# A change to a kernel

A Trainium2 kernel in raw Bass. Each change is traced through the code before it is run; then its result is given, and at the end why.

## The inputs

From the reference program:

~~~python
D_MODEL = 1024
BATCH = 1
SEQ = 128
DEPTH = 2
DEC_BATCH = 1
DEC_SEQ = 512
PAST_LEN = 256
GRID_W = 64
EPS = 1e-6
ROPE_THETA = 10000.0
BLOCK = 128
N_BRANCH = 3
A_HEADS = 8
A_NOPE = 64
A_ROPE = 32
A_QK = A_NOPE + A_ROPE
A_V = 64
Q_LORA = 384
KV_LORA = 256
B_GROUPS = 8
B_WIDTH = 512
B_CHUNK = 128
C_HEADS = 8
C_KV_HEADS = 2
C_GROUP = C_HEADS // C_KV_HEADS
C_HEAD_DIM = 64
WINDOW = 128
P_HEADS = 8
N_KEYS = 128
N_EXPERTS = N_KEYS * N_KEYS
P_QDIM = 256
P_TOPK = 16
TOKEN_BLOCK = 128
IN_SIZES = (Q_LORA, KV_LORA, A_ROPE, 2 * B_WIDTH, C_HEADS * C_HEAD_DIM,
            C_KV_HEADS * C_HEAD_DIM, C_KV_HEADS * C_HEAD_DIM, N_BRANCH * D_MODEL)
IN_DIM = sum(IN_SIZES)
IN_OFFSETS = tuple(sum(IN_SIZES[:i + 1]) for i in range(len(IN_SIZES) - 1))
kernel_name = 'hybrid_diffusion_prefix_trunk_step'
~~~

The reference program's inputs, by name, type and shape:

~~~text
x_prompt: float32 [1, 128, 1024]
x_sample: float32 [1, 512, 1024]
c: float32 [1, 1024]
cache_mla_ckv: float32 [1, 2, 256, 256]
cache_mla_krope: float32 [1, 2, 256, 32]
cache_swa_k: float32 [1, 2, 256, 2, 64]
cache_swa_v: float32 [1, 2, 256, 2, 64]
c_ctx: float32 [1024]
w_mod: float32 [2, 1024, 6144]
b_mod: float32 [2, 6144]
g_attn_norm: float32 [2, 1024]
w_in: float32 [2, 1024, 5536]
g_q_lora: float32 [2, 384]
w_uq: float32 [2, 384, 768]
g_kv_lora: float32 [2, 256]
w_ukv: float32 [2, 256, 1024]
g_qk_a_q: float32 [2, 96]
g_qk_a_k: float32 [2, 96]
w_o_a: float32 [2, 512, 1024]
g_v_b: float32 [2, 512]
w_s_b: float32 [2, 8, 128, 128]
b_s_b: float32 [2, 8, 128]
w_o_b: float32 [2, 512, 1024]
g_qk_c_q: float32 [2, 64]
g_qk_c_k: float32 [2, 64]
sink_c: float32 [2, 8]
w_o_c: float32 [2, 512, 1024]
w_out: float32 [2, 1024, 1024]
g_ffn_norm: float32 [2, 1024]
w_pq: float32 [2, 1024, 2048]
peer_keys: float32 [2, 8, 2, 128, 128]
peer_u: float32 [2, 16384, 1024]
peer_v: float32 [2, 16384, 1024]
~~~

## The kernel

This version passes the check below. Parts that the changes do not touch are left out, as marked.

~~~python
from contextlib import ExitStack
import concourse.bass as bass
from concourse import mybir
ALU = mybir.AluOpType
ACT = mybir.ActivationFunctionType
AX = mybir.AxisListType
F32 = mybir.dt.float32
U32 = mybir.dt.uint32
P = 128
D = 1024
L = 2
NT = 5
NKT = NT + 2
DK = D // P
EPS = 1e-6
H = 8
NOPE, ROPE, AQK = 64, 32, 96
QL, KVL = 384, 256
CD, CKV = 64, 2
TOPK = 16
NEXP = 128 * 128
SLOTS = H * TOPK
NEG = -1e30
LOW = -3.0e38
GELU_A = 0.7978845608028654
GELU_B = 0.044715
GAINS = {}
# ... lines 28 to 31 left out
NG = _at
UNIT = 2048
UNITS = ([(("mod", b, k), 2048) for b in range(12) for k in range(2)]
# ... lines 35 to 46 left out
UNO = {}
# ... lines 48 to 51 left out
WTOTAL = _at
NU = 3
TILES = (0, 1, 2, 3, 4)
CTX = (5, 6)
def key_tiles(t):
    return [0] if t == 0 else [1, 2, 3, 4, 5, 6]
def window_tiles(t):
    return [0] if t == 0 else [5, 6] + [k for k in (t - 1, t, t + 1) if 1 <= k <= 4]
def unit_tiles(t, m):
    return window_tiles(t) if m else key_tiles(t)
# ... lines 62 to 96 left out
def attention(l):
# ... lines 98 to 100 left out
    for u in range(n + 2):
        if u < n:
            s += [("s", l) + units[u]]
        if 1 <= u <= n:
            s += [("PT", l) + units[u - 1]]
        if u % H == 5 and u + 3 < n:
            s += [("qT", l) + units[u + 3][:2]]
        if u >= 2:
            t, m, h = units[u - 2]
            s += [("O", l, t, m, h)]
            if h == H - 1:
                s += [("om", l, t, m)]
            if m == 0 and h == 1 and t:
                s += [("oT", l, t - 1, 0), ("oT", l, t - 1, 1)]
    return s + [("oT", l, NT - 1, 0), ("oT", l, NT - 1, 1), ("rows2", l), ("keys", l), ("g2", l, 0)]
def turn(l, t, u, alone):
    s = [("tk2", l, t, u, j) for j in range(6)]
    return s + ([("tkx", l, t, u), ("tkg", l, t, u)] if alone else [])
def merge(l, gid):
    tiles = GROUPS[gid]
# ... lines 121 to 127 left out
    for j, t in enumerate(tiles):
        s += [("o", l, t, 1), ("n2", l, t)]
        s += [("hT2", l, tiles[j - 1])] if j else []
    return s + [("hT2", l, tiles[-1])]
def route(l, gid, early=None):
    s = []
    for q in range(17):
        s += [("pq", l, gid, q)] if q < 16 else []
        if q:
            s += [("sc", l, gid, q - 1)] + [("tk1", l, gid, q - 1, j) for j in range(len(GROUPS[gid]))]
        if q and q % 4 == 0 and early is not None:
            s += turn(l, early, q // 4 - 1, True)
    return s
def choose(l, t):
    return [i for u in range(4) for i in turn(l, t, u, False)] + [("tkx", l, t, 0), ("tkg", l, t, 0)]
GROUPS = {0: (0, 1, 2), 1: (3, 4)}
LAST_GROUP = max(GROUPS)
GROUP_OF = {t: g for g, ts in GROUPS.items() for t in ts}
def mod_items(l):
    s = []
    for c in range(6):
        s += [("bmod", l, c), ("mod", l, 2 * c), ("mod", l, 2 * c + 1), ("modst", l, c)]
    return s
ETILES = [(l, t) for l in range(L) for t in range(NT)]
def pieces(items):
    s = []
    for i in items:
        n = {"g": 4, "o": 4, "p": 2, "pq": 4}.get(i[0], 1)
        s += [("part", i, j, n) for j in range(n - 1)] + [i]
    return s
def cost(item):
    k = item[0]
    if k == "part":
        k, n = item[1][0], len(GROUPS[item[1][2]]) if item[1][0] == "pq" else 1
    else:
        n = len(GROUPS[item[2]]) if k in ("pq", "sc") else 1
    return {"mod": 7.0, "hT2": 1.2, "g": 1.76, "p": 1.76, "mT": 1.2, "o": 1.76, "pq": .5 * n, "sc": .25 * n,
            "n2": 3.0, "tk2": 1.5, "tk1": 1.0}.get(k, 0.1)
class Line:
    def __init__(self):
        self.points = []
    def put(self, at, items):
        self.points += [(at, i) for i in items]
    def spread(self, a, b, items):
        total = sum(cost(i) for i in items)
        at = 0.0
        for i in items:
            at += cost(i)
            self.points.append((a + (b - a) * at / total, i))
    def slots(self, l):
        n = l * NT * SLOTS
        for s in range(NT * SLOTS):
            self.put(s, [("E", n + s)])
            self.put(s + .4, [("Ea", n + s)])
            self.put(s + LAG, [("Emm", n + s)])
        for t in range(NT):
            end = (t + 1) * SLOTS - 1 + LAG
            self.put(end + .1, [("ea", l, t), ("ex", l, t)])
            after = [("sw", l, t, 0), ("sw", l, t, 1), ("ew", l, t)] + ([("g2", l, 1)] if t == 0 else []) + ([("y", t)] if l == L - 1 else [])
            self.put(end + 2.1, after)
    def items(self):
        return [i for _, i in sorted(self.points, key=lambda p: p[0])]
LAG = 1.6
# ... lines 191 to 211 left out
ITEMS = schedule()
PLACE = {it: i for i, it in enumerate(ITEMS)}
assert len(PLACE) == len(ITEMS)
NUMBER = {}
# ... lines 216 to 219 left out
ONE = ("mod", "kv", "cq", "ukv", "u", "uq", "v", "vm", "qc", "kc", "g", "p", "o", "ckvT", "cqT", "kcT", "sc", "pq", "sw")
PAIR = ("hT1", "hT2", "kaT", "mT", "qT", "s", "PT", "oT")
BANK, BEFORE, ACC_BEFORE = {}, {}, {}
# ... lines 223 to 225 left out
def _take(it, bank, n):
    BANK[it] = 512 * bank
    BEFORE[it] = sorted({h for b in range(bank, bank + n) for h in _held[b]})
    for b in range(bank, bank + n):
        _held[b] = (("om",) + it[1:4] if it[0] == "O" else it,)
        _used[b] = max(PLACE[it], PLACE.get(("part", it, 0, 2), 0), PLACE.get(("part", it, 0, 4), 0))
for _it in ITEMS:
    _k = _it[0]
    if _k == "part" and _it[2] == 0:
        _it, _k = _it[1], _it[1][0]
    elif _it in BANK or _k == "part":
        continue
    if _k == "Emm" and _it[1] % (NT * SLOTS) == 0:
        _open = True
        ACC_BEFORE[_it[1]] = sorted({h for b in range(4) for h in _held[b]})
    elif _k == "ew" and _it[2] == NT - 1:
        _open = False
        for _b in range(4):
# ... lines 244 to 251 left out
HEADS = [it for it in ITEMS if it[0] == "s"]
WIDTH = {"n1": (1, D), "ckvN": (1, KVL), "cqN": (1, QL), "kaN": (H, AQK), "qaN": (H, AQK), "vN": (1, 512), "kcN": (CKV, CD), "qcN": (H, CD)}
STAT = {}
NSTAT = 0
_n = 0
for _it in ITEMS:
    if _it[0] == "sqr":
        if _it[1:] == (_it[1], "n1", 0):
            NSTAT = 0
# ... lines 261 to 263 left out
MERGED_BEFORE = {}
# ... lines 265 to 292 left out
LOADS = []
LOAD_NO = {}
FINAL_ITEM = {}
# ... lines 296 to 303 left out
NEXT_LOADS, SPACE, TURN = {}, [], []
_lying = [None] * NU
_turns = [0] * NU
for _n, _b in enumerate(LOADS):
    _r = min(range(NU), key=lambda r: -1 if _lying[r] is None else PLACE[FINAL_ITEM[_lying[r]]])
    if _lying[_r] is not None:
        NEXT_LOADS.setdefault(FINAL_ITEM[_lying[_r]], []).append(_n)
    _lying[_r] = _b
# ... lines 312 to 314 left out
NSLOT = len(ETILES) * SLOTS
NBUF = 9
BUF = []
# ... lines 318 to 322 left out
SAME, TURN_OF = {}, {}
_at = {}
for _n, _b in enumerate(BUF):
    SAME[_n], _k = _at.get(_b, (None, 0))
    _at[_b] = (_n, _k + 1)
    TURN_OF[_n] = _k + 1
FIRST_IN = {(l, b): min(n for n in range(NSLOT) if BUF[n] == b and ETILES[n // SLOTS][0] == l) for l in range(L) for b in range(NBUF)}
FINAL_IN = {(l, b): max(n for n in range(NSLOT) if BUF[n] == b and ETILES[n // SLOTS][0] == l) for l in range(L) for b in range(NBUF)}
for _e, (_l, _t) in enumerate(ETILES):
    if _e >= 2:
        assert PLACE[("tk2", _l, _t, 0, 0)] > PLACE[("Emm", SLOTS * (_e - 1) - 1)]
    assert PLACE[("tkg", _l, _t, 0)] < PLACE[("E", SLOTS * _e)]
    if _t == 0:
        for _u in range(4):
            assert PLACE[("tkg", _l, _t, _u)] < PLACE[("E", SLOTS * _e + 32 * _u)]
def build(nc, ins, outs):
    with ExitStack() as ctx:
        sb = lambda n, s, d=F32: ctx.enter_context(nc.sbuf_tensor(n, s, d))
        semaphore = lambda n: ctx.enter_context(nc.semaphore(n))
# ... lines 342 to 349 left out
        bs = sb("bs", [P, H])
        cond = sb("cond", [P, DK, 2])
        csig = sb("csig", [P, DK * 2])
        ss = sb("ss", [P, NSTAT])
        rstd = sb("rstd", [P, NSTAT])
# ... lines 355 to 361 left out
        W0, HT0, R0 = NT * 1792, NT * 1792 + NU * UNIT, NT * 1792 + NU * UNIT + NT * D
        arena = sb("arena", [P, R0 + 22928])
        ar = lambda a, n: arena[:, a:a + n]
        at = lambda a, n: ar(R0 + a, n)
        zt = lambda t: ar(1792 * t, 1792)
        wring = [ar(W0 + r * UNIT, UNIT) for r in range(NU)]
        hT = lambda t: ar(HT0 + D * t, D).rearrange("p (k n) -> p k n", k=DK)
        hT_of = lambda ts: ar(HT0 + D * ts[0], D * len(ts)).rearrange("p (t k n) -> p t k n", t=len(ts), k=DK)
        kaT = arena[0:AQK, R0:R0 + 7168].rearrange("p (h t) -> p h t", h=H)
        va = lambda k: at(7168 + 512 * k, 512)
        kcT = arena[0:CD, R0 + 10752:R0 + 12544].rearrange("p (g t) -> p g t", g=CKV)
        vc = lambda k: at(12544 + P * k, P)
        scale1 = [at(12288 + D * c, D) for c in range(2)]
        shift1 = [at(14336 + D * c, D) for c in range(2)]
        grow1 = at(16384, D)
        scr = lambda a, n: at(17408 - 720 + a, n)
        hbuf = lambda t: scr(720 + D * (t % 2), D)
        z0 = lambda t: scr(288 * t, 288)
        kr_ctx = scr(1440, 64)
        ckvT_ctx = scr(1504, 512).rearrange("p (k t) -> p k t", k=2)
        zq = lambda t: scr(2016 + QL * t, QL)
        kbuf = lambda k: scr(3936 + 768 * (k % 2), 768)
        latT = lambda t: scr(5472 + QL * (t % 2), QL)
        vb = lambda t: scr(512 * t, 512)
        kcb = lambda t: scr(2560 + P * t, P)
        modrow = lambda c: arena[0:2, 1792 * (c % 2):1792 * (c % 2) + D]
        otok = scr(0, D)
        pb = lambda j: scr(1024 + 776 * (j % 2), 776)
        ptb = lambda j: scr(2576 + 768 * (j % 2), 768)
        qTb = lambda m: scr(4112 + D * m, D)
        oT = lambda t: zt(t)[:, 0:1536].rearrange("p (k n) -> p k n", k=12)
        merged = lambda t: at(8192 + D * GROUPS[GROUP_OF[t]].index(t), D)
        sg = lambda j: at(11264 + 512 * (j % 2), 512)
        rows2 = [[at((0 if c == 0 else 12288) + D * j, D) for j in range(3)] for c in range(2)]
        keys = at(15360, 2048).rearrange("p (q n) -> p q n", q=16)
        pqb = lambda q: at(17408 + QL * (q % 2), QL)
        scb = lambda q: at(18176 + QL * (q % 2), QL)
        cand = at(18944, 512)
        g2 = at(19456, D)
        cross = at(20480, D)
        diag = [at(21504 + P * r, P) for r in range(4)]
        index = [at(22016 + P * r, P).bitcast(U32) for r in range(2)]
        gate = [at(22272 + P * r, P) for r in range(2)]
        h2 = lambda t: zt(t)[:, 0:D]
        top_v = lambda t: zt(t)[:, 1024:1280]
        top_i = lambda t: zt(t)[:, 1280:1536].bitcast(U32)
        ring = [at(2048 * r, 2048) for r in range(4)] + [front[:, 0:2048], ar(HT0, 2048), ar(HT0 + 2048, 2048), at(8192, 2048), at(10240, 2048)]
        tmpk = [sq[:, 256 * r:256 * (r + 1)] for r in range(2)]
        _e = [R0 + 22528]
        def take(n):
            _e[0] += n
            return arena[:, _e[0] - n:_e[0]]
        i16f = take(64)
        cv = take(32)
        ci = take(32).bitcast(U32)
        cab = take(64).bitcast(U32)
        cabf = take(64)
        sel = take(64)
        esum = take(8)
        dots, gel, wts = (take(16) for _ in range(3))
        assert _e[0] <= R0 + 22928
        ps = ctx.enter_context(nc.psum_tensor("ps", [P, 8, 512], F32))
        acc = [ps[:, 2 * h:2 * h + 2, :].rearrange("p a n -> p (a n)") for h in range(2)]
        fps = ps[:, :, :].rearrange("p a n -> p (a n)")
        def psum(item):
            a = BANK[item]
            return fps[:, a:a + (D if item[0] in PAIR else 512)]
        modd = [nc.dram_tensor(f"mod_rows{l}", [2, 6144], F32, kind="Internal").ap() for l in range(L)]
        full_sem = {k: semaphore(f"full_{k}") for k in ONE + PAIR + ("O",)}
        ready_sem = {k: semaphore(f"ready_{k}") for k in ONE + PAIR + (
            "consts", "ex", "ew", "n1", "ckvN", "cqN", "kaN", "qaN", "vN", "kcN", "qcN", "om", "n2", "tk1", "tk2", "tkx", "tkg", "ea")}
        full = lambda *item: (full_sem[item[0]], NUMBER[item])
        ready = lambda *item: (ready_sem[item[0]], NUMBER[item])
        x_in, const_in, consts_in, cond_in = semaphore("x_in"), semaphore("const_in"), semaphore("consts_in"), semaphore("cond_in")
        cond_sig, cond_ready, const_ready = semaphore("cond_sig"), semaphore("cond_ready"), semaphore("const_ready")
        w_land = [semaphore(f"w_land{b}") for b in range(NU)]
        bmod_in, mod_stored = semaphore("bmod_in"), [semaphore(f"mod_stored{b}") for b in range(2)]
        rows1_in, rows2_in, g2_in = semaphore("rows1_in"), semaphore("rows2_in"), semaphore("g2_in")
        ctx_in, keys_in = semaphore("ctx_in"), semaphore("keys_in")
        sums_ready, mean_ready, root_ready = semaphore("sums_ready"), semaphore("mean_ready"), semaphore("root_ready")
        latents_stored, kv_stored, y_stored = semaphore("latents_stored"), semaphore("kv_stored"), semaphore("y_stored")
        max_ready = semaphore("max_ready")
        ob_ready = semaphore("ob_ready")
        merge_ready = semaphore("merge_ready")
        row_land = [semaphore(f"row_land{b}") for b in range(NBUF)]
        dot_done, masks_in = semaphore("dot_done"), semaphore("masks_in")
        diag_done, slot_used, acc_free = semaphore("diag_done"), semaphore("slot_used"), semaphore("acc_free")
        def block_in(b):
            return wring[SPACE[LOAD_NO[b]]][:, 0:UNO[b[2]][2]]
        def h2_of_slot(n):
            return h2(ETILES[n // SLOTS][1])
        block = ctx.enter_context(nc.Block())
        @block.sync
        def _(sp):
            def load(n):
                l, _, name = LOADS[n]
                _, at, size = UNO[name]
                src = ins["weights"][l:l + 1, at:at + P * size].rearrange("a (p n) -> (a p) n", p=P)
                sp.dma_start(wring[SPACE[n]][:, 0:size], src).then_inc(w_land[SPACE[n]], 16)
            row = lambda name, l: ins[name][l:l + 1]
            to_all = lambda r: r.partition_broadcast(P).rearrange("p a n -> p (a n)")
            for item in ITEMS:
                kind = item[0]
                l = item[1] if len(item) > 1 else None
                if kind == "start":
                    sp.dma_start(cond[:], ins["cond"]).then_inc(cond_in, 16)
                    for n in range(NU):
                        load(n)
                    sp.dma_start(ident[:], ins["ident"]).then_inc(const_in, 16)
                    sp.dma_start(mask, ins["mask"]).then_inc(masks_in, 16)
                    sp.dma_start(rope, ins["rope"]).then_inc(masks_in, 16)
                    for t in range(NT):
                        src = ins["x_prompt"][0] if t == 0 else ins["x_sample"][0, (t - 1) * P:t * P, :]
                        sp.dma_start(x[:, t, :], src).then_inc(x_in, 16)
                elif kind == "consts":
                    if l:
                        sp.wait_ge(slot_used, FINAL_IN[0, 4] + 1)
                        sp.dma_start(mask, ins["mask"]).then_inc(masks_in, 16)
                        sp.dma_start(rope, ins["rope"]).then_inc(masks_in, 16)
                    sp.dma_start(gains, to_all(row("gains", l))).then_inc(consts_in, 16)
                    sp.dma_start(bs[:], row("b_s", l).rearrange("a p n -> (a p) n")).then_inc(consts_in, 16)
                elif kind == "bmod":
                    c = item[2]
                    n = l * 6 + c
                    if n >= 2:
                        sp.wait_ge(mod_stored[n % 2], 16 * (n // 2))
                    if l and c < 2:
                        sp.wait_ge(dot_done, 2 * SLOTS)
                    src = row("b_mod", l)[:, c * D:(c + 1) * D].partition_broadcast(2).rearrange("p a n -> p (a n)")
                    sp.dma_start(modrow(c), src).then_inc(bmod_in, 16)
                elif kind == "modst":
                    c = item[2]
                    sp.wait_ge(*ready("mod", l, 2 * c + 1))
                    sp.dma_start(modd[l][:, c * D:(c + 1) * D], modrow(c)).then_inc(mod_stored[c % 2], 16)
                elif kind == "rows1":
                    for e in range(2):
                        sp.wait_ge(mod_stored[e], 16 * (3 * l + 1))
                    if l:
                        sp.wait_ge(*ready("n2", 0, NT - 1))
                        sp.wait_ge(*full("sc", 0, LAST_GROUP, 15))
                    for dst, k in ((scale1, 1), (shift1, 0)):
                        for c in range(2):
                            sp.dma_start(dst[c], to_all(modd[l][c:c + 1, k * D:(k + 1) * D])).then_inc(rows1_in, 16)
                    sp.dma_start(grow1, to_all(row("g_norm", l)[:, 0:D])).then_inc(rows1_in, 16)
                elif kind == "rows2":
                    for e in range(2):
                        sp.wait_ge(mod_stored[e], 16 * (3 * l + 3))
                    sp.wait_ge(*ready("oT", l, NT - 1, 1))
                    for j, k in enumerate((2, 4, 3)):
                        for c in range(2):
                            sp.dma_start(rows2[c][j], to_all(modd[l][c:c + 1, k * D:(k + 1) * D])).then_inc(rows2_in, 16)
                    sp.dma_start(cross, to_all(row("g_norm", l)[:, D:2 * D])).then_inc(rows2_in, 16)
                elif kind == "g2":
                    c = item[2]
                    if c:
                        sp.wait_ge(*ready("ew", l, 0))
                    sp.dma_start(g2, to_all(modd[l][c:c + 1, 5 * D:6 * D])).then_inc(g2_in, 16)
                elif kind == "outlat":
                    sp.wait_ge(*ready("ckvN", l, 0))
                    sp.dma_start(outs["new_mla_ckv"][0, l], z0(0)[:, 0:KVL]).then_inc(latents_stored, 16)
                    sp.dma_start(outs["new_mla_krope"][0, l], z0(0)[:, KVL:288]).then_inc(latents_stored, 16)
                elif kind == "outkv":
                    sp.wait_ge(*ready("kcN", l, 0))
                    sp.dma_start(outs["new_swa_k"][0, l].rearrange("p g n -> p (g n)"), kcb(0)).then_inc(kv_stored, 16)
                    sp.dma_start(outs["new_swa_v"][0, l].rearrange("p g n -> p (g n)"), vc(0)).then_inc(kv_stored, 16)
                elif kind == "ctx":
                    sp.wait_ge(*ready("hT1", l, NT - 1))
                    sp.dma_start(ckvT_ctx, row("ctx_ckvT", l).rearrange("a p k t -> (a p) k t")).then_inc(ctx_in, 16)
                    sp.dma_start(kr_ctx, row("ctx_kr", l).rearrange("a p n -> (a p) n")).then_inc(ctx_in, 16)
                    sp.dma_start(kcT[:, :, NT * P:], row("ctx_kT", l).rearrange("a p g t -> (a p) g t")).then_inc(ctx_in, 16)
                    sp.dma_start(at(12544 + NT * P, 2 * P).rearrange("p (t n) -> p t n", t=2), row("ctx_v", l).rearrange("a p t n -> (a p) t n")).then_inc(ctx_in, 16)
                elif kind == "keys":
                    sp.dma_start(keys, row("keysT", l).rearrange("a p q n -> (a p) q n")).then_inc(keys_in, 16)
                elif kind == "y":
                    t = item[1]
# ... lines 537 to 546 left out
        def _(pool):
# ... lines 548 to 550 left out
            for item in ITEMS:
                if item[0] == "sqr":
                    number, a = STAT[item[1:]]
                    cols, width = WIDTH[item[2]]
                    pool.wait_ge(sums_ready, number)
                    nc.gpsimd.tensor_scalar(ss[:, a:a + cols], ss[:, a:a + cols], 1.0 / width, EPS, ALU.mult, ALU.add).then_inc(mean_ready, 1)
                    pool.wait_ge(mean_ready, number)
                    nc.gpsimd.tensor_tensor(rstd[:, a:a + cols], ss[:, a:a + cols], mhalf[:].to_broadcast([P, cols]), ALU.pow).then_inc(root_ready, 1)
                elif item[0] == "qT" and item[2:] == (0, 0):
                    l = item[1]
                    for n in range(l * NT * SLOTS, (l + 1) * NT * SLOTS):
                        t, slot = n // SLOTS % NT, n % SLOTS
                        if slot % 32 == 0:
                            pool.wait_ge(*ready("tk2", l, t, slot // 32, 5))
                        if n == FIRST_IN[l, BUF[n]] and BUF[n] == 4:
                            pool.wait_ge(*ready("oT", l, NT - 1, 1))
                        if SAME[n] is not None:
                            pool.wait_ge(slot_used, SAME[n] + 1)
                        if n == FIRST_IN[l, BUF[n]] and BUF[n] == 5:
                            pool.wait_ge(*full("pq", l, GROUP_OF[1], 15))
                        if n == FIRST_IN[l, BUF[n]] and BUF[n] in (6, 7, 8):
                            pool.wait_ge(*full("pq", l, LAST_GROUP, 15))
                        pool.indirect_dma_start(
                            out=ring[BUF[n]], out_offset=None, in_=ins["experts"],
                            in_offset=bass.IndirectOffsetOnAxis(ap=index[n // SLOTS % 2][:, slot:slot + 1], axis=0)
                        ).then_inc(row_land[BUF[n]], 16)
        @block.tensor
        def _(pe):
            MM = nc.tensor.matmul
            TR = nc.tensor.transpose
            landed = set()
            def weight(b):
                if b not in landed:
                    landed.add(b)
                    n = LOAD_NO[b]
                    pe.wait_ge(w_land[SPACE[n]], 16 * TURN[n])
                return block_in(b)
            def project(dst, lhs, blocks, cols, steps):
                for k in steps:
                    w = weight(blocks[k // 4]).rearrange("p (k n) -> p k n", k=4)
                    last = MM(dst[:, 0:cols], lhs[:, k, :], w[:, k % 4, :], start=k == 0, stop=k == DK - 1)
                return last
            pe.wait_ge(cond_ready, 1)
            for item in ITEMS:
                if item[0] == "part":
                    _, item, piece, count = item
                else:
                    count = {"g": 4, "o": 4, "p": 2, "pq": 4}.get(item[0], 1) if (("part", item, 0, 2) in PLACE or ("part", item, 0, 4) in PLACE) else 1
                    piece = count - 1
                kind = item[0]
                l = item[1] if len(item) > 1 else None
                if item in BANK:
                    if piece == 0:
                        for before in BEFORE[item]:
                            pe.wait_ge(*ready(*before))
                    dst = psum(item)
                done = lambda op: op.then_inc(full_sem[kind], 1) if piece == count - 1 else op
                steps = lambda n: range(piece * n // count, (piece + 1) * n // count)
                blocks = blocks_of(item)
                if kind == "mod":
                    for k in range(DK):
                        w = weight(blocks[k // 4]).rearrange("p (k n) -> p k n", k=4)
                        last = MM(dst[0:2, :], cond[:, k, :], w[:, k % 4, :], start=k == 0, stop=k == DK - 1)
                    done(last)
                elif kind == "hT1":
                    t = item[2]
                    if t == 0 and l == 0:
                        pe.wait_ge(const_in, 16)
                    pe.wait_ge(*ready("n1", l, t))
                    for k in range(DK):
                        last = TR(dst[:, k * P:(k + 1) * P], hbuf(t)[:, k * P:(k + 1) * P], ident[:])
                    done(last)
                elif kind == "hT2":
                    t = item[2]
                    pe.wait_ge(*ready("n2", l, t))
                    for k in range(DK):
                        last = TR(dst[:, k * P:(k + 1) * P], h2(t)[:, k * P:(k + 1) * P], ident[:])
                    done(last)
                elif kind in ("kv", "cq", "u", "v", "qc", "kc"):
                    t = item[2]
                    if kind == "kv":
                        pe.wait_ge(*ready("hT1", l, t))
                    cols = {"kv": 288, "cq": QL, "kc": 256}.get(kind, 512)
                    done(project(dst, hT(t), blocks, cols, steps(DK)))
                elif kind == "ckvT":
                    t = item[2]
# ... lines 637 to 640 left out
                elif kind == "ukv":
                    k0, half = item[2:]
                    if k0 in CTX:
                        pe.wait_ge(ctx_in, 64 * (l + 1))
# ... lines 645 to 649 left out
                    for k in range(2):
                        last = MM(dst, src[:, k, :], w[:, k, half * 512:(half + 1) * 512], start=k == 0, stop=k == 1)
                    done(last)
                elif kind == "kaT":
# ... lines 654 to 664 left out
                elif kind == "uq":
                    t, half = item[2:]
                    pe.wait_ge(*ready("cqT", l, t))
                    w = weight(blocks[0]).rearrange("p (k n) -> p k n", k=3)
                    for k in range(3):
                        last = MM(dst[:, 0:384], latT(t)[:, k * P:(k + 1) * P], w[:, k, :], start=k == 0, stop=k == 2)
                    done(last)
                elif kind == "vm":
# ... lines 673 to 675 left out
                    for g in range(H):
                        last = MM(dst[:, g * 64:(g + 1) * 64], w[:, g, :], vb(t)[:, g * 64:(g + 1) * 64], start=True, stop=True)
                    done(last)
                elif kind == "kcT":
# ... lines 680 to 695 left out
                elif kind == "s":
# ... lines 697 to 712 left out
                    while c < len(ks):
                        n = 1
                        while c + n < len(ks) and ks[c + n] == ks[c] + n and (c + n) % 4:
                            n += 1
                        masks = [(c + d, int(ks[c + d] > t)) for d in range(n) if m and t and ks[c + d] < 5 and ks[c + d] != t]
                        last = MM(dst[:, c * P:(c + n) * P], q, run[:, g, ks[c] * P:(ks[c] + n) * P], start=True, stop=not masks)
                        for e, (pos, side) in enumerate(masks):
                            last = MM(dst[:, pos * P:(pos + 1) * P], ident[:], mask[:, side, :], start=False, stop=e == len(masks) - 1)
                        c += n
                    if m:
# ... lines 723 to 821 left out
        def _(act):
            A = nc.scalar.activation
            act.wait_ge(cond_in, 16)
            A(csig[:], cond[:].rearrange("p k s -> p (k s)"), ACT.Tanh, scale=0.5).then_inc(cond_sig, 1)
            for item in ITEMS:
                kind = item[0]
# ... lines 828 to 926 left out
                elif kind == "ex":
                    t = item[2]
                    e = l * NT + t
                    act.wait_ge(slot_used, SLOTS * (e + 1))
                    if e:
                        act.wait_ge(*full("sw", *ETILES[e - 1], 1))
                    A(cross[0:64, :], acc[1][0:64, :], ACT.Copy)
                    out(A(cross[64:128, :], acc[0][64:128, :], ACT.Copy))
                elif kind == "Ea":
                    n = item[1]
                    c, s = n % 16, n % SLOTS
                    act.wait_ge(dot_done, n + 1)
                    A(gel[:, c:c + 1], dots[:, c:c + 1], ACT.Gelu_apprx_tanh)
                    act.drain()
                    A(wts[:, c:c + 1], gel[:, c:c + 1], ACT.Copy, scale=gate[n // SLOTS % 2][:, s:s + 1])
                    act.drain()
                    if n >= 4:
# ... lines 944 to 946 left out
        def _(dve):
            V = nc.vector
            TT, TS, STT = V.tensor_tensor, V.tensor_scalar, V.scalar_tensor_tensor
            V.memset(iota[:], 0.0)
            dve.drain()
            for w in (1, 2, 4, 8):
                TS(iota[:, w:2 * w], iota[:, 0:w], float(w), None, ALU.add)
                dve.drain()
            dve.wait_ge(cond_sig, 1)
            cflat = cond[:].rearrange("p k s -> p (k s)")
            STT(csig[:], csig[:], 1.0, cflat, ALU.add, ALU.mult)
            dve.drain()
            TS(cflat, csig[:], 0.5, None, ALU.mult).then_inc(cond_ready, 1)
            def gain(name, heads):
                a, n = GAINS[name]
                return gains[:, a:a + n].unsqueeze(1).to_broadcast([P, heads, n])
            def root():
                a, y, t = s1[:], r1[:], t1[:]
                TS(a, a, 1.0 / D, EPS, ALU.mult, ALU.add)
                dve.drain()
                TS(t.bitcast(U32), a.bitcast(U32), 1, None, ALU.logical_shift_right)
                dve.drain()
                TS(y.bitcast(U32), t.bitcast(U32), -1.0, 1597463007.0, ALU.mult, ALU.add)
                dve.drain()
                for _ in range(3):
                    STT(t, y, y, a, ALU.mult, ALU.mult)
                    dve.drain()
                    TS(t, t, -0.5, 1.5, ALU.mult, ALU.add)
                    dve.drain()
                    TT(y, y, t, ALU.mult)
                    dve.drain()
            def head_norm(src3, heads, n, gname, r):
                TT(src3, src3, r.unsqueeze(2).to_broadcast([P, heads, n]), ALU.mult)
                dve.drain()
                TT(src3, src3, gain(gname, heads), ALU.mult)
                dve.drain()
            def rotate(src3, heads, half, tile, at):
                c = rope[:, tile - 1, at:at + half].unsqueeze(1).to_broadcast([P, heads, half])
                s = rope[:, tile - 1, at + half:at + 2 * half].unsqueeze(1).to_broadcast([P, heads, half])
                a, b = src3[:, :, 0:half], src3[:, :, half:2 * half]
                t = sq[:, 0:2 * heads * half].rearrange("p (e h n) -> p e h n", e=2, h=heads)
                TT(t[:, 0], a, s, ALU.mult)
                TT(t[:, 1], b, s, ALU.mult)
# ... lines 990 to 993 left out
                TT(a, a, t[:, 1], ALU.subtract)
                TT(b, b, t[:, 0], ALU.add)
                dve.drain()
            def top16(vals, inds, src, tmp):
                V.max(vals[:, 0:8], src)
                dve.drain()
                V.max_index(inds[:, 0:8], vals[:, 0:8], src)
                V.match_replace(tmp, vals[:, 0:8], src, LOW)
                dve.drain()
                V.max(vals[:, 8:16], tmp)
                dve.drain()
                V.max_index(inds[:, 8:16], vals[:, 8:16], tmp)
            heads_of = lambda a, h: a.rearrange("p (h n) -> p h n", h=h)
            wide = [P, 2, 16, 16]
            c4 = cand.rearrange("p (h a b) -> p h a b", h=2, a=16)
            cv3 = cv.rearrange("p (h k) -> p h k", h=2)
            for item in ITEMS:
                kind = item[0]
                l = item[1] if len(item) > 1 else None
                done = lambda op: op.then_inc(ready_sem[kind], 1)
                if kind == "start":
                    dve.wait_ge(const_in, 16)
                    dve.wait_ge(masks_in, 32)
                elif kind == "consts":
                    dve.wait_ge(consts_in, 32 * (l + 1))
                    dve.wait_ge(masks_in, 32 * (l + 1))
                    for name, d in (("qa", AQK), ("qc", CD)):
                        a, n = GAINS[name]
                        last = TS(gains[:, a:a + n], gains[:, a:a + n], float(d) ** -0.5, None, ALU.mult)
                    done(last)
                    dve.drain()
                elif kind == "mod":
                    b = item[2]
                    c = b // 2
                    if b % 2 == 0:
                        dve.wait_ge(bmod_in, 16 * (6 * l + c + 1))
                    dve.wait_ge(*full(*item))
                    row = modrow(c)[:, b % 2 * 512:(b % 2 + 1) * 512]
                    if c == 2:
                        TT(row, psum(item)[0:2, :], row, ALU.add)
                        dve.drain()
                        done(TS(row, row, 0.5, None, ALU.mult))
                    else:
                        done(TT(row, psum(item)[0:2, :], row, ALU.add))
                elif kind == "sqr":
                    what, t = item[2:]
                    a = STAT[item[1:]][1]
                    heads, width = WIDTH[what]
                    if what == "n1":
                        src = x[:, t, :]
                        if (l, t) == (0, 0):
                            dve.wait_ge(x_in, 16 * NT)
                    elif what == "ckvN":
                        dve.wait_ge(*ready("kv", l, t))
                        src = z0(t)[:, 0:KVL]
                    elif what == "cqN":
                        dve.wait_ge(*ready("cq", l, t))
                        src = zq(t)
                    elif what == "vN":
                        dve.wait_ge(*ready("v", l, t))
                        src = vb(t)
                    elif what == "kaN":
                        src = heads_of(kbuf(t), H)
                        if t == CTX[0]:
                            dve.wait_ge(ctx_in, 64 * (l + 1))
# ... lines 1059 to 1071 left out
                    if heads == 1:
                        V.tensor_tensor_reduce(out=sq[:, 0:width], in0=src, in1=src, scale=1.0, scalar=0.0,
                                               op0=ALU.mult, op1=ALU.add, accum_out=ss[:, a:a + 1]).then_inc(sums_ready, 1)
                    else:
                        w3 = heads_of(sq[:, 0:heads * width], heads)
                        TT(w3, src, src, ALU.mult)
                        dve.drain()
                        V.tensor_reduce(ss[:, a:a + heads], w3, AX.X, ALU.add).then_inc(sums_ready, 1)
                    dve.drain()
                elif kind in WIDTH:
# ... lines 1082 to 1084 left out
                    r = rstd[:, a:a + heads]
                    if kind == "n1" and t == 0:
                        dve.wait_ge(rows1_in, 80 * (l + 1))
                        for c in range(2):
                            STT(scale1[c], scale1[c], 1.0, grow1, ALU.add, ALU.mult)
                        dve.drain()
                    dve.wait_ge(root_ready, number)
                    if kind == "n1":
# ... lines 1093 to 1095 left out
                        dve.drain()
                        done(TT(hbuf(t), hbuf(t), shift1[min(t, 1)], ALU.add))
                        dve.drain()
                    elif kind in ("ckvN", "cqN", "vN"):
# ... lines 1100 to 1127 left out
                elif kind == "vm":
                    t = item[2]
                    dve.wait_ge(*ready("u", l, t))
                    dve.wait_ge(*full(*item))
                    done(TT(heads_of(sq[:, 0:512], H), heads_of(psum(item), H), bs[:].unsqueeze(2).to_broadcast([P, H, 64]), ALU.add))
                    dve.drain()
                    TT(zt(t)[:, 0:512], zt(t)[:, 0:512], sq[:, 0:512], ALU.mult).then_inc(ob_ready, 1)
                    dve.drain()
                elif kind == "s":
# ... lines 1137 to 1139 left out
                    dve.wait_ge(*full(*item))
                    V.tensor_reduce(negm[:, c:c + 1], psum(item)[:, 0:n], AX.X, ALU.max, negate=True).then_inc(max_ready, 1)
                elif kind == "om":
                    t, m = item[2:]
# ... lines 1144 to 1153 left out
                elif kind == "p":
# ... lines 1155 to 1166 left out
                    else:
                        done(STT(sq[:, 0:512], sg(j), 1.0, psum(item), ALU.add, ALU.mult))
                        dve.drain()
                        TT(m, m, sq[:, 0:512], ALU.add).then_inc(merge_ready, 1)
                        dve.drain()
                elif kind == "o":
# ... lines 1173 to 1200 left out
                elif kind == "tk2":
# ... lines 1202 to 1204 left out
                    if j == 0:
                        if u == 0 and e0 >= 2:
                            dve.wait_ge(slot_used, SLOTS * (e0 - 1))
                        v4 = top_v(t)[:, u * 64:(u + 1) * 64].rearrange("p (h e k) -> p h e k", h=2, e=2)
                        TT(c4, v4[:, :, 0, :].unsqueeze(3).to_broadcast(wide), v4[:, :, 1, :].unsqueeze(2).to_broadcast(wide), ALU.add)
# ... lines 1210 to 1246 left out
                elif kind == "E":
                    n = item[1]
                    dve.wait_ge(row_land[BUF[n]], 16 * TURN_OF[n])
                    V.tensor_tensor_reduce(out=sq[:], in0=ring[BUF[n]][:, 0:D], in1=h2_of_slot(n), scale=1.0, scalar=0.0,
                                           op0=ALU.mult, op1=ALU.add, accum_out=dots[:, n % 16:n % 16 + 1]).then_inc(dot_done, 1)
                    dve.drain()
                elif kind == "ea":
                    t = item[2]
                    e = l * NT + t
                    dve.wait_ge(slot_used, SLOTS * (e + 1))
                    if t < 2:
                        dve.wait_ge(g2_in, 16 * (2 * l + t + 1))
# ... lines 1259 to 1263 left out
                elif kind == "ew":
                    t = item[2]
                    for c in range(2):
                        half = slice(c * 512, (c + 1) * 512)
                        dve.wait_ge(*full("sw", l, t, c))
                        TT(sq[:, half], psum(("sw", l, t, c)), g2[:, half], ALU.mult).then_inc(ready_sem["sw"], 1)
                    dve.drain()
                    done(TT(x[:, t, :], x[:, t, :], sq[:], ALU.add))
# ... lines 1272 to 1318 left out
    cond = np.concatenate([a["c_ctx"][None], a["c"]], axis=0)
# ... lines 1320 to 1327 left out
    row, col = (pos // 64).astype(np.float32), (pos % 64).astype(np.float32)
# ... lines 1329 to 1336 left out
_OUTS = {
# ... lines 1338 to 1340 left out
def kernel(**inputs):
    import concourse.bacc as _bacc
    from concourse.bass_utils import run_bass_kernel_spmd as _run
    nc = _bacc.Bacc("TRN2", target_bir_lowering=False, num_devices=1)
    arrays = lay_out(inputs)
    ins = {n: nc.dram_tensor(f"in_{n}", v.shape, mybir.dt.from_np(v.dtype), kind="ExternalInput").ap() for n, v in arrays.items()}
    outs = {n: nc.dram_tensor(f"out_{n}", s, F32, kind="ExternalOutput").ap() for n, s in _OUTS.items()}
    build(nc, ins, outs)
    r = _run(nc, [{f"in_{n}": v for n, v in arrays.items()}], core_ids=[0])
    return tuple(r.results[0][f"out_{n}"] for n in _OUTS)
~~~

## The check

Each version is built for the chip and then run in the instruction-level simulator with its race detector on. The run must end, and the outputs must be finite and agree with the reference within bounds. A version can fail by a data race, a semaphore race, a deadlock, NaN or inf, wrong values, a read of memory that it has not written, or a refusal by the build. The simulator fills memory that was never written with NaN and refuses most reads of bytes that still belong to an earlier tile.

## Change 1, to the kernel above

~~~diff
--- before.py
+++ after.py
@@ -146,7 +146,8 @@
 def mod_items(l):
     s = []
     for c in range(6):
-        s += [("bmod", l, c), ("mod", l, 2 * c), ("mod", l, 2 * c + 1), ("modst", l, c)]
+        s += [("bmod", l)] if c == 0 else []
+        s += [("mod", l, 2 * c), ("mod", l, 2 * c + 1)] + ([("modst", l, (c - 1) // 4)] if c in (1, 5) else [])
     return s
 ETILES = [(l, t) for l in range(L) for t in range(NT)]
 def pieces(items):
@@ -384,7 +385,7 @@
         latT = lambda t: scr(5472 + QL * (t % 2), QL)
         vb = lambda t: scr(512 * t, 512)
         kcb = lambda t: scr(2560 + P * t, P)
-        modrow = lambda c: arena[0:2, 1792 * (c % 2):1792 * (c % 2) + D]
+        modrow = lambda c, g: arena[32 * g:32 * g + 2, 256 * c:256 * (c + 1)]
         otok = scr(0, D)
         pb = lambda j: scr(1024 + 776 * (j % 2), 776)
         ptb = lambda j: scr(2576 + 768 * (j % 2), 768)
@@ -481,21 +482,23 @@
                     sp.dma_start(gains, to_all(row("gains", l))).then_inc(consts_in, 16)
                     sp.dma_start(bs[:], row("b_s", l).rearrange("a p n -> (a p) n")).then_inc(consts_in, 16)
                 elif kind == "bmod":
-                    c = item[2]
-                    n = l * 6 + c
-                    if n >= 2:
-                        sp.wait_ge(mod_stored[n % 2], 16 * (n // 2))
-                    if l and c < 2:
-                        sp.wait_ge(dot_done, 2 * SLOTS)
-                    src = row("b_mod", l)[:, c * D:(c + 1) * D].partition_broadcast(2).rearrange("p a n -> p (a n)")
-                    sp.dma_start(modrow(c), src).then_inc(bmod_in, 16)
+                    if l:
+                        for half in range(2):
+                            sp.wait_ge(mod_stored[half], 64)
+                        sp.wait_ge(*ready("tkg", l - 1, 1, 0))
+                        sp.wait_ge(dot_done, SLOTS)
+                    for g in range(4):
+                        src = row("b_mod", l).rearrange("a (n g j) -> a n g j", g=4, j=P)[:, :, g, :].partition_broadcast(2).rearrange("p a n j -> p (a n) j")
+                        sp.dma_start(arena[32 * g:32 * g + 2, 0:1536].rearrange("p (n j) -> p n j", j=P), src).then_inc(bmod_in, 16)
                 elif kind == "modst":
-                    c = item[2]
-                    sp.wait_ge(*ready("mod", l, 2 * c + 1))
-                    sp.dma_start(modd[l][:, c * D:(c + 1) * D], modrow(c)).then_inc(mod_stored[c % 2], 16)
+                    half = item[2]
+                    a, b = ((0, 2), (2, 6))[half]
+                    sp.wait_ge(*ready("mod", l, 2 * b - 1))
+                    for g in range(4):
+                        dst = modd[l][:, a * D:b * D].rearrange("p (n g j) -> p n g j", g=4, j=P)[:, :, g, :]
+                        sp.dma_start(dst, arena[32 * g:32 * g + 2, 256 * a:256 * b].rearrange("p (n j) -> p n j", j=P)).then_inc(mod_stored[half], 16)
                 elif kind == "rows1":
-                    for e in range(2):
-                        sp.wait_ge(mod_stored[e], 16 * (3 * l + 1))
+                    sp.wait_ge(mod_stored[0], 64 * (l + 1))
                     if l:
                         sp.wait_ge(*ready("n2", 0, NT - 1))
                         sp.wait_ge(*full("sc", 0, LAST_GROUP, 15))
@@ -504,8 +507,7 @@
                             sp.dma_start(dst[c], to_all(modd[l][c:c + 1, k * D:(k + 1) * D])).then_inc(rows1_in, 16)
                     sp.dma_start(grow1, to_all(row("g_norm", l)[:, 0:D])).then_inc(rows1_in, 16)
                 elif kind == "rows2":
-                    for e in range(2):
-                        sp.wait_ge(mod_stored[e], 16 * (3 * l + 3))
+                    sp.wait_ge(mod_stored[1], 64 * (l + 1))
                     sp.wait_ge(*ready("oT", l, NT - 1, 1))
                     for j, k in enumerate((2, 4, 3)):
                         for c in range(2):
@@ -610,7 +612,8 @@
                 if kind == "mod":
                     for k in range(DK):
                         w = weight(blocks[k // 4]).rearrange("p (k n) -> p k n", k=4)
-                        last = MM(dst[0:2, :], cond[:, k, :], w[:, k % 4, :], start=k == 0, stop=k == DK - 1)
+                        for g in range(4):
+                            last = MM(dst[32 * g:32 * g + 2, 0:P], cond[:, k, :], w[:, k % 4, g * P:(g + 1) * P], start=k == 0, stop=k == DK - 1)
                     done(last)
                 elif kind == "hT1":
                     t = item[2]
@@ -1025,16 +1028,18 @@
                 elif kind == "mod":
                     b = item[2]
                     c = b // 2
-                    if b % 2 == 0:
-                        dve.wait_ge(bmod_in, 16 * (6 * l + c + 1))
+                    if b == 0:
+                        dve.wait_ge(bmod_in, 64 * (l + 1))
                     dve.wait_ge(*full(*item))
-                    row = modrow(c)[:, b % 2 * 512:(b % 2 + 1) * 512]
+                    for g in range(4):
+                        row = modrow(c, g)[:, b % 2 * P:(b % 2 + 1) * P]
+                        last = TT(row, psum(item)[32 * g:32 * g + 2, 0:P], row, ALU.add)
                     if c == 2:
-                        TT(row, psum(item)[0:2, :], row, ALU.add)
-                        dve.drain()
-                        done(TS(row, row, 0.5, None, ALU.mult))
-                    else:
-                        done(TT(row, psum(item)[0:2, :], row, ALU.add))
+                        dve.drain()
+                        for g in range(4):
+                            row = modrow(c, g)[:, b % 2 * P:(b % 2 + 1) * P]
+                            last = TS(row, row, 0.5, None, ALU.mult)
+                    done(last)
                 elif kind == "sqr":
                     what, t = item[2:]
                     a = STAT[item[1:]][1]
~~~

### Trace

1. The diff, hunk by hunk.
- `mod_items`: one `("bmod", l)` per layer, and `("modst", l, 0)` after c=1 and `("modst", l, 1)` after c=5.
- `modrow(c, g)`: now partitions 32g..32g+1, columns 256c..256c+255 of `arena`, so columns 0:1536 in all, inside `zt(0)`.
- SP `bmod`: four DMAs on `bmod_in`; waits on `mod_stored`, `ready("tkg", l-1, 1, 0)` and `dot_done >= SLOTS` (was `2 * SLOTS`).
- SP `modst`: four DMAs per half on `mod_stored[half]`.
- SP `rows1`, `rows2`: each waits on one `mod_stored` semaphore, at 64(l+1).
- PE `mod`: four matmuls per k into `dst[32g:32g+2, 0:128]`.
- DVE `mod`: one `bmod_in` wait per layer, four adds, and four scalings for c=2.

`schedule`, `blocks_of` and the middle of `tk1`/`tk2` are left out, so the place of layer 1's `mod_items` is not printed.

2. Do the layouts agree? `b_mod` has 6144 = 12·4·128 columns, index n·512 + g·128 + j. Group g lands at `arena[32g:32g+2, n·128 + j]`. Block b = 2c + b%2 is read at 256c + (b%2)·128 = 128b, which is n=b. Check b=0 → 0:128, b=5 → 640:768, b=11 → 1408:1536. The matmul for g takes weight columns g·128..(g+1)·128 of block b, the same output column b·512 + g·128 + j. Store half 0 takes `arena` 0:512 (n=0..3) to `modd` 0:2048. Half 1 takes 512:1536 (8 blocks) to 2048:6144 = 8·512. The shapes match on both sides, and the SBUF side takes partitions from dim 0 only. The source merge "(a n)" has a of size 1.

3. Can four accumulation groups share one bank? Each has `start=k == 0`, interleaved over g. The Trainium skill, page "PSUM — Partial Sum Buffer", states that a first matmul clears the written-bits only for the bank on the quadrants it writes, and that groups in different quadrants of one bank are independent. With M=2, group g writes quadrant g only, so g=1's start leaves g=0's bits set. The same page quotes that different column tiles may use one bank together; all four use rows from partition 0 with K=128, one row tile. Output starts 0/32/64/96 are the column positions that the TensorE page of the skill allows. `done(last)` is on k=7, g=3, and matmuls complete in program order, so it covers all 32.

4. DVE operands. `TT(row, psum[32g:32g+2, 0:P], row)` has one PSUM input and one SBUF input, both starting at 32g, fp32. The four adds touch disjoint partitions, so none reads what its neighbour wrote. For c=2, `dve.drain()` stands between the adds and the scalings. Successive `mod` items touch different columns. Only the last of four instructions increments `ready_sem["mod"]`, and the DVE queue is a strict FIFO, so the store and the next PE user of the bank wait on the last of the group.

5. Semaphore counts, layer 0. `bmod_in` gets 4·16 = 64 and DVE waits 64 at b=0: the full count. `modst` half 0 waits `ready("mod", 0, 3)`, covering b=0..3; half 1 waits `ready("mod", 0, 11)`. `mod_stored[0]` reaches 64 and `rows1` waits 64; it reads k=1 and k=0, columns 0:2048, exactly half 0. `rows2` reads k=2, 4, 3, all in half 1, after `mod_stored[1] >= 64`. `g2` reads k=5 with no wait of its own, but SP issues it after `rows2` (order at the end of `attention`), whose wait has passed.

6. Counts, layer 1. `bmod` waits both `mod_stored` at 64 before overwriting the staging area. The layer-1 increments are issued by SP after those waits, and after `rows1`/`rows2` of layer 0, so no wait at 64 can be met by a mix. `bmod_in` goes 64 → 128; the second four DMAs issue after `mod_stored` waits that follow DVE's wait at 64. Waits at 128 are full counts.

7. Layer 0: is the staging area overwritten before half 1 is stored? `zt(0)` is next written by `u` (left out), on a path that has `rows1_in`, whose only wait on `mod_stored` is the one on `mod_stored[0]`. The old code had the same shape of exposure but different rows: c=4 in `zt(0)`, c=5 in `zt(1)`, with `rows1` waiting only for the first store on each semaphore. What orders the later `zt` writes after those stores is not printed in full. One candidate is visible: weight loads issued by SP are waited on by PE. The diff changes every printed wait on `mod_stored`, and none for the c=4 store from `zt(0)[0:1024]` (third increment of `mod_stored[0]`) sits before `u`. An unprinted wait on `mod_stored` at 16·(3l+3) would now be a partial count, and the diff touches none. This remains open as a possibility, not shown.

8. Layer 1: who still reads `zt(0)[0:1536]` when `bmod` writes it? The old rows covered columns 0:1024 of `zt(0)` and `zt(1)`, that is `h2(0)` and `h2(1)`, hence `dot_done >= 2 * SLOTS`. The new area covers `h2(0)` (0:1024), `top_v(0)` (1024:1280) and `top_i(0)` (1280:1536), and nothing of `zt(1)`, which starts at 1792. `h2(0)` is read by `E` for n=0..127; `dot_done >= 128` is the increment of n=127. PE's `hT2` read of `h2(0)` precedes `pq`, `sc` and `tk2`, which the gathers wait on, so it is covered through `row_land` and `dot_done`. `oT(0)` = 0:1536 was read earlier still, before `n2`.

9. `top_v(0)` and `top_i(0)`. `tk2` reads `top_v(t)` on DVE. Pool waits `ready("tk2", 0, 0, 3, 5)` before the gather of slot 96, and DVE's `E` at n=127 follows that landing, so all `tk2` of tile 0 precede `dot_done = 128`. The assert `PLACE[("tkg", l, 0, u)] < PLACE[("E", 32u)]` puts tile 0's `tkx`/`tkg` before those `E` items as well. The extra `ready("tkg", 0, 1, 0)` wait is later on the same counter than tile 0's turns if they are placed first.

10. Can the new waits deadlock? `("tkg", 0, 1, 0)` exists: the assert names it for every tile, placed before `("E", 128)`. The old SP item already blocked at the same place until `dot_done >= 256`, which needs `E` 128..255 and so comes after that `tkg`. The new waits are met no later than the old one. SP has fewer `modst` waits than before, and none new in kind: `ready("mod", l, 3)` and `ready("mod", l, 11)` were both waited before.

11. Weighing. Indices, counts and PSUM groups close on printed lines. No fault is certain. Two risks remain: the builder's acceptance of a matmul output at partition 96, which the skill allows, and the layer-0 reuse of `zt(0)` against the half-1 store, where the old code had an equal exposure with c=4. The riskiest new access is the layer-1 `bmod` write over `h2(0)`, `top_v(0)` and `top_i(0)`, closed by `sp.wait_ge(dot_done, SLOTS)` together with `sp.wait_ge(*ready("tkg", l - 1, 1, 0))`. The forecast is a pass, with a refusal at build or a race on `zt(0)` as the next candidates.

Verdict before the run: it passes the check (chance of passing: 62 in 100).

### Result

The version passed the check. It also gave the right result on a Trainium2 chip.

## Why change 1 passed

A near version failed with a semaphore race:

~~~text
SemaphoreRace: SP (I-129) waits for semaphore $184 mod_stored >= 64, which can be met by SP (I-87) (incremented it to 16), SP (I-88) (incremented it to 32), SP (I-89) (incremented it to 48), SP (I-90) (incremented it to 64) and also by SP (I-124) (incremented it to 80), SP (I-125) (incremented it to 96), SP (I-126) (incremented it to 112), SP (I-127) (incremented it to 128): on hardware the wait may pass after either.
~~~

From that version to this one:

~~~diff
--- before.py
+++ after.py
@@ -437,5 +437,5 @@
         cond_sig, cond_ready, const_ready = semaphore("cond_sig"), semaphore("cond_ready"), semaphore("const_ready")
         w_land = [semaphore(f"w_land{b}") for b in range(NU)]
-        bmod_in, mod_stored = semaphore("bmod_in"), semaphore("mod_stored")
+        bmod_in, mod_stored = semaphore("bmod_in"), [semaphore(f"mod_stored{b}") for b in range(2)]
         rows1_in, rows2_in, g2_in = semaphore("rows1_in"), semaphore("rows2_in"), semaphore("g2_in")
         ctx_in, keys_in = semaphore("ctx_in"), semaphore("keys_in")
@@ -484,5 +484,6 @@
                 elif kind == "bmod":
                     if l:
-                        sp.wait_ge(mod_stored, 128)
+                        for half in range(2):
+                            sp.wait_ge(mod_stored[half], 64)
                         sp.wait_ge(*ready("tkg", l - 1, 1, 0))
                         sp.wait_ge(dot_done, SLOTS)
@@ -496,7 +497,7 @@
                     for g in range(4):
                         dst = modd[l][:, a * D:b * D].rearrange("p (n g j) -> p n g j", g=4, j=P)[:, :, g, :]
-                        sp.dma_start(dst, arena[32 * g:32 * g + 2, 256 * a:256 * b].rearrange("p (n j) -> p n j", j=P)).then_inc(mod_stored, 16)
+                        sp.dma_start(dst, arena[32 * g:32 * g + 2, 256 * a:256 * b].rearrange("p (n j) -> p n j", j=P)).then_inc(mod_stored[half], 16)
                 elif kind == "rows1":
-                    sp.wait_ge(mod_stored, 64 * (2 * l + 1))
+                    sp.wait_ge(mod_stored[0], 64 * (l + 1))
                     if l:
                         sp.wait_ge(*ready("n2", 0, NT - 1))
@@ -507,5 +508,5 @@
                     sp.dma_start(grow1, to_all(row("g_norm", l)[:, 0:D])).then_inc(rows1_in, 16)
                 elif kind == "rows2":
-                    sp.wait_ge(mod_stored, 64 * (2 * l + 2))
+                    sp.wait_ge(mod_stored[1], 64 * (l + 1))
                     sp.wait_ge(*ready("oT", l, NT - 1, 1))
                     for j, k in enumerate((2, 4, 3)):
~~~

The most fragile place is the hand-over from the `modst` stores to the `rows1` loads through `modd[l]`. Each half is four DMAs of 16, so 64 per half and layer. `rows1` reads columns 0:2048, which half 0 writes.

The message prints SP's wait `mod_stored >= 64` as I-129, after both sets of four increments, I-87 to I-90 and I-124 to I-127. They count from 16 to 128, so they are the first eight stores, half 0 and half 1 of layer 0. The only printed wait on `mod_stored` of that version with the value 64 is `sp.wait_ge(mod_stored, 64 * (2 * l + 1))` at l = 0. With one semaphore, eight stores are issued before that wait, no printed wait on `mod_stored` stands between the halves, and 64 is a partial count of 128.

The rule comes from the Trainium skill, page "DMA: Bandwidth & Descriptors": completion is not FIFO per issuing engine, and with two DMAs in flight on one semaphore the later one's increments can fill the count. On a chip `rows1` could then read `modd` before half 0 has landed (not run).

This version keeps `[semaphore(f"mod_stored{b}") for b in range(2)]` and stores with `.then_inc(mod_stored[half], 16)`. `sp.wait_ge(mod_stored[0], 64 * (l + 1))` then counts only half 0's four stores. Layer 1's stores are issued after `sp.wait_ge(mod_stored[half], 64)` in `bmod`, so 64 and 128 are full counts.

The trace in hindsight. Steps 5 and 6 decided it: each `mod_stored[half]` wait is a full count. Step 3 closed the shared PSUM bank by quadrant.



Step 6's "after `rows1`/`rows2` of layer 0", step 7, step 8's chain from `hT2` to the gathers, and step 9's "if they are placed first" rested on left-out lines of `schedule`, the PE block and the ACT block. Step 7 left the layer-0 reuse of `zt(0)` open: the race detector reported no race there. The build accepted the matmul output at partition 96, and the chip run gave the right result.

To carry over. When a change regroups DMA stores and a later wait is meant for only some of them, list every DMA on that semaphore issued before the wait. The waited value must equal the sum of all of them, unless every increment it leaves out is ordered after those it counts, for example by an earlier wait that saw the first group's full count before the next group was issued; otherwise add such an ordering or give each group its own semaphore.
